# A change to a kernel

A Trainium2 kernel in raw Bass. Each change is traced through the code before it is run; then its result is given, and at the end why.

## The inputs

From the reference program:

~~~python
D_MODEL = 1024
BATCH = 1
SEQ = 256
DEPTH = 2
GRID_W = 64
CTX_LEN = 256
MLA_HEADS = 8
QK_NOPE = 64
QK_ROPE = 32
V_HEAD = 64
Q_LORA = 384
KV_LORA = 256
CONV_CH = 256
CONV_WIDTH = 31
SC_CH = 256
SC_WIDTH = 3
N_BRANCH = 3
D_FF = int(math.ceil(8 * D_MODEL / 3 / 256)) * 256
N_MOD = 6
ROPE_THETA = 10000.0
EPS = 1e-6
Q_BLOCK = 128
Q_A_END = Q_LORA
KV_A_END = Q_A_END + KV_LORA + QK_ROPE
GLU_END = KV_A_END + 2 * CONV_CH
SC_END = GLU_END + 3 * SC_CH
GATE_END = SC_END + N_BRANCH * D_MODEL
IN_COLS = GATE_END
kernel_name = 'hybrid_mla_conformer_shortconv_dit'
_drawn_inputs = setup_inputs
def setup_inputs(seed: int = 0) -> dict:
    key = jax.random.key(seed)
    ks = iter(jax.random.split(key, 32))
    def nrm(shape, scale):
        return jax.random.normal(next(ks), shape, jnp.float32) * scale
    def gain(shape):
        return 1.0 + nrm(shape, 0.02)
    return {
        'x': nrm((BATCH, SEQ, D_MODEL), 1.0),
        'c': nrm((BATCH, D_MODEL), 1.0),
        'ctx': nrm((BATCH, CTX_LEN, D_MODEL), 1.0),
        'c_ctx': nrm((D_MODEL,), 1.0),
        'w_mod': nrm((DEPTH, D_MODEL, N_MOD * D_MODEL), 0.5 * D_MODEL ** -0.5),
        'b_mod': nrm((DEPTH, N_MOD * D_MODEL), 0.01),
        'ln1_g': gain((DEPTH, D_MODEL)),
        'w_in': nrm((DEPTH, D_MODEL, IN_COLS), D_MODEL ** -0.5),
        'q_a_norm_g': gain((DEPTH, Q_LORA)),
        'w_q_b': nrm((DEPTH, Q_LORA, MLA_HEADS * (QK_NOPE + QK_ROPE)), Q_LORA ** -0.5),
        'kv_a_norm_g': gain((DEPTH, KV_LORA)),
        'w_kv_b': nrm((DEPTH, KV_LORA, MLA_HEADS * (QK_NOPE + V_HEAD)), KV_LORA ** -0.5),
        'w_mla_o': nrm((DEPTH, MLA_HEADS * V_HEAD, D_MODEL), (MLA_HEADS * V_HEAD) ** -0.5),
        'conv_dw': nrm((DEPTH, CONV_WIDTH, CONV_CH), CONV_WIDTH ** -0.5),
        'conv_dw_b': nrm((DEPTH, CONV_CH), 0.01),
        'conv_ln_g': gain((DEPTH, CONV_CH)),
        'conv_ln_b': nrm((DEPTH, CONV_CH), 0.01),
        'w_conv_o': nrm((DEPTH, CONV_CH, D_MODEL), CONV_CH ** -0.5),
        'sc_dw': nrm((DEPTH, SC_WIDTH, SC_CH), SC_WIDTH ** -0.5),
        'w_sc_o': nrm((DEPTH, SC_CH, D_MODEL), SC_CH ** -0.5),
        'w_o': nrm((DEPTH, D_MODEL, D_MODEL), D_MODEL ** -0.5),
        'ln2_g': gain((DEPTH, D_MODEL)),
        'w_ff1': nrm((DEPTH, D_MODEL, D_FF), D_MODEL ** -0.5),
        'w_ff3': nrm((DEPTH, D_MODEL, D_FF), D_MODEL ** -0.5),
        'w_ff2': nrm((DEPTH, D_FF, D_MODEL), D_FF ** -0.5),
        'final_g': gain((D_MODEL,)),
    }
def setup_inputs(seed=0):
    import zlib
    import numpy as np
    out = dict(_drawn_inputs(seed))
    spreads = {}
    factors = {'ctx': 4.631,
     'b_mod': 3.288,
     'ln1_g': 5.147,
     'q_a_norm_g': 27.337,
     'w_q_b': 2.718,
     'kv_a_norm_g': 26.359,
     'conv_dw_b': 64.0,
     'conv_ln_g': 200.0,
     'conv_ln_b': 200.0,
     'ln2_g': 21.222,
     'final_g': 23.082}
    for name, (base, spread) in spreads.items():
        noise = np.random.default_rng([zlib.crc32(name.encode()), seed]).standard_normal(out[name].shape)
        drawn = base * np.exp(spread * noise) if base else spread * noise
        out[name] = __import__('jax').numpy.asarray(drawn.astype(out[name].dtype))
    for name, factor in factors.items():
        out[name] = (out[name] * factor).astype(out[name].dtype)
    return out
~~~

## The kernel

This version passes the check below. Parts that the changes do not touch are left out, as marked.

~~~python
import math
from contextlib import ExitStack, contextmanager
import concourse.bass as bass
from concourse import mybir
D = 1024
SEQ = 256
DEPTH = 2
HEADS, NOPE, ROPE, VH = 8, 64, 32, 64
QL, KVL = 384, 256
CH = 256
TAPS, SC_TAPS = 31, 3
FF = 2816
GRID_W = 64
EPS = 1e-6
P = 128
DT = D // P
T = 2 * SEQ
# ... lines 18 to 22 left out
SCALE = (NOPE + ROPE) ** -0.5
# ... lines 24 to 28 left out
TURN = 16
STEPS = 8
STEP_AFTER = (5, 8, 11, 14)
BRANCH_FOLDS = [10, 11, 18, 19, 22, 23, 26, 27]
FF_VECTORS = [(0, 5, 2), (1, 0, 2), (1, 1, 2), (1, 2, 1), (1, 3, 1), (1, 4, 1), (1, 5, 1)]
# ... lines 34 to 42 left out
PART = DT // PARTS
LN1, LN2, QG, KVG, CB, LNG, LNB, CDW, SCW = 0, 8, 16, 19, 21, 23, 25, 27, 27 + 2 * TAPS
# ... lines 45 to 55 left out
AHEAD = 3
# ... lines 57 to 78 left out
    before = [(t, t.n, k) for t, k in steps]
    with eng.Fori(0, times) as i:
        for t, _, k in before:
# ... lines 82 to 88 left out
        self.bank, self.done, self.before, self.drained = bank, done, before, drained
class Place:
    def __init__(self):
        self.chunk, self.tiles, self.operand, self.unit, self.duo, self.square, self.added, self.heads, self.gates, self.mod = (Tally() for _ in range(10))
        self.turn = self.layers = self.fours = 0
# ... lines 94 to 99 left out
    def tile(self):
        b = self.ring % 4
        self.ring += 1
        before = self.uses[b].now()
        return Tile(b, self.tiles.next(), before, self.uses[b].next())
    @contextmanager
    def loop(self, eng, times, chunks=0, tiles=0, operands=0, units=0, duos=0, squares=0, heads=0, gates=0, mods=0, extra=()):
        self.ring = 0
        steps = [(self.chunk, chunks), (self.tiles, tiles), (self.operand, operands),
                 (self.unit, units), (self.duo, duos), (self.square, squares), (self.heads, heads), (self.gates, gates), (self.mod, mods), *extra]
        steps += [(u, (tiles - b + 3) // 4 if tiles > b else 0) for b, u in enumerate(self.uses)]
# ... lines 111 to 114 left out
def build(nc, x, c, ctx_in, c_ctx, w_mod, b_mod, ln1_g, w_in, q_a_norm_g, w_q_b, kv_a_norm_g,
# ... lines 116 to 120 left out
    with stack:
        def sb(name, shape, dt=F32):
            return stack.enter_context(nc.sbuf_tensor(name, shape, dt))
        def sem(name):
            return stack.enter_context(nc.semaphore(name))
        X = sb("X", [P, DT, T])
        Wraw = sb("Wraw", [P, SLOTS, SLOT])
        Whi = sb("Whi", [P, SLOTS, SLOT], F32R)
        Wlo = sb("Wlo", [P, SLOTS, SLOT], F32R)
        Hhi = sb("Hhi", [P, DT, T], F32R)
        Hlo = sb("Hlo", [P, DT, T], F32R)
        G = sb("G", [P, DT, T])
        Uhi = sb("Uhi", [P, 9, T], F32R)
        Ulo = sb("Ulo", [P, 9, T], F32R)
        QT, CT0, AT0, CO0, SO0 = 0, 3, 5, 0, 2
        ATT = sb("ATT", [P, 7 * T])
# ... lines 137 to 140 left out
        PR = sb("PR", [P, 2, T])
# ... lines 142 to 144 left out
        U = sb("U", [P, 2, 2, SEQ + 2 * PAD])
        ACC = sb("ACC", [P, 2, T])
        C = sb("C", [P, 2, 2, SEQ + 2])
        BG = sb("BG", [P, 2, T])
        V = sb("V", [P, 4, HEADS * VH])
        SQ, TG = V[:, 0:2, :], V[:, 2:4, :]
        SUM = sb("SUM", [P, T])
        ROOT = sb("ROOT", [P, T])
        RT = sb("RT", [P, 4])
        LINES = sb("LINES", [P, 2, D])
        GATE_ROW, GAIN_ROW = LINES[:, 0, :], LINES[:, 1, :]
        RSTD = sb("RSTD", [P, T])
        Z = sb("Z", [P, 2, T])
        TAB = sb("TAB", [P, 2, T])
        COS, SIN = TAB[:, 0, :], TAB[:, 1, :]
        IDN = sb("IDN", [P, P])
        ONES = sb("ONES", [P, P])
        ROWSEL = sb("ROWSEL", [P, 64])
        PAR = sb("PAR", [P, 4, P])
        XS = PAR[:, 3, P // 2:P // 2 + 12].rearrange("p (a n) -> p a n", a=3)
        MOD = sb("MOD", [P, DEPTH, NMOD * DT, 2])
        AV = sb("AV", [P, DT, 2])
        CTH = sb("CTH", [P, 16])
        CS = sb("CS", [P, 2, DT])
        CV = sb("CV", [P, DT, 32])
        WARM = sb("WARM", [P, 8])
        NM = sb("NM", [P, 2])
        RS = sb("RS", [P, 2])
        RR = sb("RR", [P, 2])
# ... lines 174 to 196 left out
        S = [stack.enter_context(nc.psum_tensor(f"scores{b}", [P, T], F32)) for b in range(2)]
        PT = stack.enter_context(nc.psum_tensor("probsT", [P, T], F32))
        PV = stack.enter_context(nc.psum_tensor("attended", [P, T], F32))
        BY_TOKEN = [(S[0], S[1]), (PT, PV)]
        XT = G[:, 0:4, :]
        def channel_block(i, j):
            return 2 * (i % 2) + j
        def down_order():
            return [(0, (18, 19)), (1, (18, 19)), (2, (18, 19)), (0, (20, 21)), (1, (20, 21)), (2, (20, 21)), (3, (18, 19, 20, 21))]
        x_in = [sem("x_in"), sem("ctx_in")]
        x_squared = sem("x_squared")
# ... lines 208 to 213 stand in the diff
        padded = sem("padded")
        raw_in = [sem(f"raw_in{b}") for b in range(SLOTS)]
        values_in = sem("values_in")
        fours_in = sem("fours_in")
        slot_free = sem("slot_free")
        hi_done = sem("hi_done")
        lo_done = [sem(f"lo_done{b}") for b in range(SLOTS)]
# ... lines 221 to 228 left out
        selector = sem("selector")
        mod_rows = sem("mod_rows")
        mod_cols = sem("mod_cols")
        mod_done = sem("mod_done")
        tile_done = sem("tile_done")
        drained = [sem(f"drained{b}") for b in range(4)]
        sq_done = sem("sq_done")
        sq_summed = sem("sq_summed")
        root_done = sem("root_done")
# ... lines 238 to 251 left out
        pool_step = sem("pool_step")
# ... lines 253 to 272 left out
        def parts(kind, slot):
# ... lines 274 to 280 left out
            if kind == "rope":
                both = Whi[:, slot, 0:DT * 2 * ROPE].rearrange("p (g e n) -> p g e n", g=DT, e=2)
                src = Wraw[:, slot, 0:DT * ROPE].rearrange("p (g n) -> p g n", g=DT)
                return [(src, both[:, :, 0, :], both[:, :, 1, :])]
# ... lines 285 to 293 left out
        def split_hi(act, at, kind):
# ... lines 295 to 305 left out
            if at.tiles.n:
                act.wait_ge(tile_done, at.tiles.now())
            for raw, hi, _ in parts(kind, slot):
# ... lines 309 to 311 left out
        def split_lo(eng, mine, at, kind):
            slot = at.chunk.n % SLOTS
            if slot % 2 == mine if at.split_by_slot else mine:
                eng.wait_ge(hi_done, at.chunk.now() + 1)
                for raw, hi, lo in parts(kind, slot):
                    last = eng.tensor_tensor(lo, raw, hi.bitcast(F32), ALU.subtract)
                last.then_inc(lo_done[slot], 1)
# ... lines 319 to 324 stand in the diff
            return Z[:, i // 2 % 2, half[i % 2]]
        def by_stream(ap, l):
            return ap.rearrange("p (s n) -> p s n", s=2)[:, 0:NS[l], :]
        def duos_of(l):
            return [(s * SEQ + q * P, 2 * s, 4 - 2 * s) for s in range(NS[l]) for q in range(2)]
        def stat_root(l, k):
            return k + 1 + (1 if l == 0 and k == 4 else 2 if l else 0) + 5 * l
        @block.sync
        def _(sp):
            at = Place()
            def load(w, row0, k, col, width):
# ... lines 336 to 341 left out
                sp.dma_start(Wraw[:, slot, 0:k * width].rearrange("p (k n) -> p k n", k=k),
                             w[row0:row0 + k * P, bass.ds(col, width)].rearrange(
# ... lines 344 to 384 left out
            for l in range(DEPTH):
# ... lines 386 to 471 left out
                def loaded():
# ... lines 473 to 476 left out
                    for n in range(len(FF_FOLDS)):
                        if sent == (3 if n < MSLOTS else min(FF_FOLDS[n - MSLOTS] + 7, LAST_FF)):
                            of, v, _ = FF_VECTORS[n // STEPS]
# ... lines 480 to 496 left out
            for b, h, src, ready, n in ((0, 0, 0, out_scaled, 1), (0, 1, 1, out_scaled, 2),
                                        (1, 0, 4, out_ready, 1), (1, 1, 3, out_scaled, 3)):
                sp.wait_ge(ready, n)
                sp.dma_start(out[0, b * P:(b + 1) * P, h * T:(h + 1) * T], X[:, src, :]).then_inc(stored, 16)
            sp.wait_ge(stored, 64)
        @block.gpsimd
        def _(pool):
            at = Place()
            step = Tally()
            def mark(ins):
                ins.then_inc(pool_step, 1)
                return step.next()
            v = mark(pool.memset(IDN[:, :], 0.0))
            pool.memset(CV[:, :, :], 0.0).then_inc(consts, 1)
            pool.memset(ONES[:, :], 1.0).then_inc(consts, 1)
            mark(pool.memset(ROWSEL[:, :], 0.0))
            pool.wait_ge(pool_step, v)
            pool.affine_select(out=IDN[:, :], in_=IDN[:, :], compare_op=ALU.not_equal, fill=1.0,
                               base=0, pattern=[[-1, P]], channel_multiplier=1).then_inc(consts, 1)
            pool.wait_ge(pool_step, step.now())
            pool.memset(ROWSEL[:, 31:32], 1.0).then_inc(selector, 1)
            def clear_sum(roots):
                if roots:
                    pool.wait_ge(root_done, roots)
                v = mark(pool.memset(SUM[:, :], 0.0))
                pool.wait_ge(pool_step, v)
            def add_square(n):
                slot = at.square.n % 2
                if at.added.n:
                    pool.wait_ge(sq_summed, at.added.n)
                pool.wait_ge(sq_done, at.square.n + 1)
                pool.tensor_tensor(SUM[:, 0:n], SUM[:, 0:n], SQ[:, slot, 0:n], ALU.add).then_inc(sq_summed, 1)
                at.square.next()
                at.added.next()
            def add_halves():
                for s in range(2):
                    look()
                    slot = at.square.n % 2
                    pool.wait_ge(sq_summed, at.added.n)
                    pool.wait_ge(sq_done, at.square.n + 1)
                    pool.tensor_tensor(SUM[:, half[s]], SUM[:, half[s]], SQ[:, slot, half[s]],
                                       ALU.add).then_inc(sq_summed, 1)
                    at.square.n += 2
                    at.added.next()
            def look(kind="plain"):
                split_lo(pool, 0, at, kind)
            for _ in range(AHEAD):
# ... lines 544 to 548 left out
            for l in range(DEPTH):
                TQ = NS[l] * SEQ
                nxt = ahead(projection_kinds(l), HEAD_KINDS)
                def step_in():
                    look(next(nxt))
                clear_sum(stat_root(l, 0))
                if l == 0:
                    next(nxt)
                for _ in range(5 if l else 4):
                    step_in()
                at.square.n += 2
                for _ in range(2):
                    add_square(TQ)
                    step_in()
                at.square.next()
                for _ in range(9):
                    step_in()
# ... lines 566 to 580 left out
                clear_sum(stat_root(l, 2))
# ... lines 582 to 586 left out
                else:
                    look()
                    at.square.next()
                for g, n in enumerate(FF_GROUPS if l == 0 else []):
                    last = g == len(FF_GROUPS) - 1
                    with at.loop(pool, n // 2, chunks=4):
                        for _ in range(4):
                            look()
                    if last:
                        clear_sum(stat_root(l, 4))
# ... lines 597 to 600 left out
                    else:
                        with at.loop(pool, 2, chunks=4):
                            for _ in range(4):
                                look()
        @block.scalar
        def _(act):
# ... lines 607 to 609 left out
            def copy_out(dst, n=T, func=ACT.Copy, scale=1.0, m=P):
                t = at.tile()
                act.wait_ge(tile_done, t.done)
                act.activation(dst, banks[t.bank][0:m, 0:n], func, scale=scale).then_inc(drained[t.bank], 1)
                return t
            def square(src, n, i, count):
                slot = at.square.n % 2
                if i >= 2:
                    act.wait_ge(sq_summed, at.added.n + i - 1)
                if i == count - 1 and count > 2:
                    at.added.n += count - 1
                act.activation(SQ[:, slot, 0:n], src, ACT.Square).then_inc(sq_done, 1)
                at.square.next()
            def root(n, width):
                t = at.tile()
# ... lines 625 to 630 stand in the diff
                act.activation(WARM[:, w:w + 1], ONES[:, 0:1], ACT.Sqrt)
            def mod_row(part=None):
                n = P if part is not None else T if at.turn == PARTS else T // 2
                if at.turn == PARTS:
                    act.wait_ge(mod_used, TURN)
                elif part is None:
                    act.wait_ge(summed, at.turn - PARTS)
                else:
                    act.wait_ge(first_used, part + 1)
                if at.turn:
                    act.wait_ge(mod_cols, at.turn)
                act.activation(ROW[:, 0:n], S[0][:, 0:n], ACT.Copy).then_inc(mod_rows, 1)
                at.turn += 1
            def operand(dst, src, z=True, scale=1.0):
# ... lines 645 to 647 left out
                act.activation(dst, src, ACT.Copy, scale=scale).then_inc(op_hi, 1)
                at.operand.next()
            def normed_h(l, mod, n_streams, blocks=range(DT)):
                for k in blocks:
                    for s in range(n_streams):
                        at.z += 1
                        act.wait_ge(z_done, at.z)
                        last = act.activation(Hhi[:, k, half[s]], Z[:, k % 2, half[s]], ACT.Identity,
                                              bias=MOD[:, l, mod * DT + k, s:s + 1])
# ... lines 657 to 662 left out
            for row, v in ((LN1, ln1_g), (LN2, ln2_g), (QG, q_a_norm_g), (KVG, kv_a_norm_g),
# ... lines 664 to 671 left out
            for _ in range(2 * DT):
# ... lines 673 to 675 left out
            for i in range(4):
# ... lines 677 to 679 left out
                act.activation(flat((SQ, Z)[i % 2]), flat(G[:, 2 * i:2 * i + 2, :]), ACT.Square,
                               accum_out=XS[:, 0, i:i + 1]).then_inc(x_squared, 1)
            act.wait_ge(x_squared, 4)
            act.activation(XS[:, 1, :], XS[:, 0, :], ACT.Sqrt, bias=EPS, scale=1.0 / D).then_inc(root_done, 1)
            act.wait_ge(drained[cond.bank], cond.drained)
            act.activation(CTH[:, :], PAR[:, 3, CVEC:CVEC + 2 * DT], ACT.Tanh, scale=0.5).then_inc(cond_tanh, 1)
            act.wait_ge(x_spread, 1)
            act.activation(RSTD[:, :], PV[:, :], ACT.Copy).then_inc(x_norm, 1)
# ... lines 688 to 691 left out
            for l in range(DEPTH):
# ... lines 693 to 702 left out
                def step_in():
                    look(next(nxt))
                for j in range(2):
                    if l or j:
                        step_in()
                    t = at.tile()
                    act.wait_ge(tile_done, t.done)
                    square(banks[t.bank][:, :], T, j, 2)
                step_in()
                copy_out(TG[:, 0, 0:TQ], TQ, ACT.Tanh, 0.5)
                step_in()
                at.tile()
                step_in()
# ... lines 716 to 736 stand in the diff
                    act.wait_ge(drained[glu[j].bank], glu[j].drained)
                    copy_out(TG[:, j, 0:TQ], TQ)
                product = []
                for j in range(2):
                    step_in()
                    product.append(at.tile())
                for j in range(2):
                    step_in()
# ... lines 745 to 753 left out
                def queries_out(t):
                    act.wait_ge(tile_done, t.done)
                    act.activation(Qb[0:NOPE, 0, 0:TQ], banks[t.bank][0:NOPE, 0:TQ], ACT.Copy,
                                   scale=SCALE).then_inc(q_nope, 1)
                    act.activation(Qb[0:NOPE, 1, 0:TQ], banks[t.bank][NOPE:2 * NOPE, 0:TQ], ACT.Copy,
                                   scale=SCALE).then_inc(drained[t.bank], 1)
                def gate_out(t, m):
                    act.wait_ge(tile_done, t.done)
                    act.activation(G[:, m, 0:TQ], banks[t.bank][:, 0:TQ], ACT.Tanh, scale=0.5).then_inc(drained[t.bank], 1)
# ... lines 763 to 772 left out
                def pair(p):
                    last, looks = p == PAIRS - 1, iter(pair_looks(p))
                    at.ring = 0
                    def exps(d):
                        kt = duos[d][2]
                        for h in range(2):
# ... lines 779 to 781 left out
                            act.activation(PR[:, h, 0:kt * P], S[h][:, 0:kt * P], ACT.Exp, bias=NM[:, h:h + 1],
                                           accum_out=RS[:, h:h + 1]).then_inc(exp_done, 1)
                    def copies(d, heads=range(2)):
                        kt = duos[d][2]
                        for h in heads:
# ... lines 787 to 789 left out
                            act.activation(PTs[:, h, 0:kt * P], PT[:, 0:kt * P], ACT.Copy).then_inc(turned_copied, 1)
# ... lines 791 to 811 left out
                    act.activation(Uhi[:, p + AT0, 0:TQ], PV[:, 0:TQ], ACT.Copy).then_inc(op_hi, 1)
# ... lines 813 to 861 left out
                def merged_out(i):
                    for k in (2 * i, 2 * i + 1):
                        if k == DT - 1:
                            act.wait_ge(tile_done, at.tiles.now() - 2)
# ... lines 866 to 877 left out
                def seam(next_l, mod):
                    def half_square(t, m, s):
                        slot = at.square.n % 2
                        act.wait_ge(drained[t.bank], t.drained)
                        if s == 0:
                            act.wait_ge(sq_summed, at.added.n + m - 1)
                        act.activation(SQ[:, slot, half[s]], X[:, m, half[s]], ACT.Square).then_inc(sq_done, 1)
                        at.square.next()
                    def half_root(s):
                        t = at.tile()
                        act.wait_ge(tile_done, t.done)
                        act.activation(ROOT[:, half[s]], banks[t.bank][:, half[s]], ACT.Sqrt, bias=EPS,
                                       scale=1.0 / D).then_inc(root_done, 1)
                    def half_h(k, s):
                        at.z += 1
                        act.wait_ge(z_done, at.z)
                        act.activation(Hhi[:, k, half[s]], z_part(k), ACT.Identity,
                                       bias=MOD[:, next_l, mod * DT + k, s:s + 1]).then_inc(op_hi, 1)
# ... lines 896 to 925 left out
                if l:
# ... lines 927 to 931 left out
                    for i in range(FF_PAIRS + 1):
                        if i < FF_PAIRS:
                            for j in range(2):
# ... lines 935 to 937 left out
                                act.activation(TG[:, j, 0:TQ], banks[t.bank][:, 0:TQ], ACT.Tanh,
                                               scale=0.5).then_inc(gate_tanh, 1)
# ... lines 940 to 961 left out
                for g, n in enumerate(FF_GROUPS):
                    last = g == len(FF_GROUPS) - 1
                    def hidden(i):
                        for j in range(2):
# ... lines 966 to 968 left out
                            act.activation(TG[:, j, 0:TQ], banks[t.bank][:, 0:TQ], ACT.Tanh,
                                           scale=0.5).then_inc(gate_tanh, 1)
# ... lines 971 to 996 left out
            for b in range(2):
# ... lines 998 to 1004 left out
                act.activation(RT[:, b:b + 1], XS[:, 0, 2 * b + 1:2 * b + 2], ACT.Sqrt,
                               bias=XS[:, 1, b:b + 1]).then_inc(root_done, 1)
            act.wait_ge(fin_gain, 1)
            act.wait_ge(fin_root, 2)
            act.activation(X[:, 4, :], X[:, 4, :], ACT.Copy, scale=RT[:, 3:4]).then_inc(out_ready, 1)
        @block.vector
        def _(dve):
# ... lines 1012 to 1014 left out
            def mark(ins):
                ins.then_inc(dve_step, 1)
                return step.next()
# ... lines 1018 to 1031 left out
            def mod_add_part(part):
                at.turn += 1
                dve.wait_ge(mod_cols, at.turn)
                here = slice(part * PART, (part + 1) * PART)
                for s in range(2):
                    last = dve.tensor_tensor(
                        MOD[:, 0, 0:TURN, s].rearrange("p (h k) -> p h k", h=2)[:, :, here],
                        PT[:, 0:P].rearrange("p (h k r) -> p h k r", h=2, k=PART)[:, :, :, s],
                        PAR[:, 2, 0:TURN].rearrange("p (h k) -> p h k", h=2)[:, :, here], add)
                last.then_inc(mod_done, 1)
# ... lines 1042 to 1063 left out
            def mod_add_vector(l, v, streams):
                at.turn += 1
                dve.wait_ge(mod_cols, at.turn)
                a = l * NMOD * DT
                for s in range(streams):
                    last = dve.tensor_tensor(
                        MOD[:, l, v * DT:(v + 1) * DT, s].rearrange("p (j b) -> p b j", b=2),
                        PT[:, 0:T // 2].rearrange("p (b j r) -> p b j r", b=2, j=4)[:, :, :, s],
                        PAR[:, 2, a + v * DT:a + (v + 1) * DT].rearrange("p (j b) -> p b j", b=2), add)
                last.then_inc(mod_done, 1)
            def mod_add(l, turn):
                at.turn += 1
                dve.wait_ge(mod_cols, at.turn)
                first = turn * TURN
                for s in range(2):
                    last = dve.tensor_tensor(
                        MOD[:, l, first:first + TURN, s].rearrange("p (j c) -> p c j", c=4),
                        PT[:, :].rearrange("p (c j r) -> p c j r", c=4, j=4)[:, :, :, s],
                        PAR[:, 2, first + l * NMOD * DT:first + l * NMOD * DT + TURN].rearrange("p (j c) -> p c j", c=4), add)
                last.then_inc(mod_done, 1)
            def take_root(n, roots, t=None):
                t = t or at.tile()
                settle()
# ... lines 1087 to 1092 stand in the diff
                    ins = [dve.scalar_tensor_tensor(dst, src, scale, hi.bitcast(F32), mult, sub)]
                elif shift is not None:
                    ins = [dve.scalar_tensor_tensor(dst[:, h], src[:, h], b, hi[:, h].bitcast(F32), add, sub)
                           for h, b in shift]
                else:
                    ins = [dve.tensor_tensor(dst, src, hi.bitcast(F32), sub)]
                ins[-1].then_inc(op_lo, 1)
                at.operand.next()
            def gains(l, mod, gain, n_streams, a=0, b=DT):
                settle()
                dve.wait_ge(mod_done, at.turn)
                for s in range(n_streams):
                    mark(dve.scalar_tensor_tensor(AV[:, a:b, s], MOD[:, l, (mod + 1) * DT + a:(mod + 1) * DT + b, s], 1.0,
                                                  PAR[:, l, gain + a:gain + b], add, mult))
            def normed_h(l, mod, n_streams, a=0, b=DT):
# ... lines 1108 to 1111 left out
                for k in range(a, b):
                    settle()
                    for s in range(n_streams):
                        dve.scalar_tensor_tensor(Z[:, k % 2, half[s]], X[:, k, half[s]], AV[:, k, s:s + 1],
                                                 RSTD[:, half[s]], mult, mult).then_inc(z_done, 1)
# ... lines 1117 to 1119 left out
            def seam(residual, look, l, mod, gain):
                def half_root(s, roots):
                    t = at.tile()
                    settle()
                    dve.wait_ge(root_done, roots)
                    dve.reciprocal(RSTD[:, half[s]], ROOT[:, half[s]]).then_inc(drained[t.bank], 1)
                    through(t)
                def half_low(k, s):
                    low(Hlo[:, k, half[s]], z_part(k), Hhi[:, k, half[s]],
                        shift=[(slice(None), MOD[:, l, mod * DT + k, s:s + 1])])
                def half_h(s, between):
                    settle()
                    made = at.operand.now()
                    for k in range(DT):
                        if k >= 4:
                            dve.wait_ge(op_lo, made + k - 3)
                        dve.scalar_tensor_tensor(z_part(k), X[:, k, half[s]], AV[:, k, s:s + 1],
                                                 RSTD[:, half[s]], mult, mult).then_inc(z_done, 1)
# ... lines 1138 to 1143 left out
                roots = stat_root(0, 4) if mod else stat_root(1, 0)
                at.square.n += DT + 2
                residual(WHOLE, 0)
                look()
                residual(WHOLE + 1, 0)
                gains(l, mod, gain, 2)
                half_root(0, roots - 1)
# ... lines 1151 to 1163 stand in the diff
                low_part(tiles - 1)
            def keep_raw(k, n):
                t = full()
                dve.wait_ge(sq_done, at.square.next())
                dve.tensor_copy(G[:, k, 0:n], banks[t.bank][:, 0:n]).then_inc(drained[t.bank], 1)
            dve.wait_ge(consts, 3)
            for i in range(2 * DT):
# ... lines 1171 to 1173 left out
                if i == ROOT_AFTER:
                    dve.wait_ge(root_done, 1)
                    mark(dve.reciprocal(XS[:, 2, :], XS[:, 1, :]))
                    after_all()
                    for j in range(4):
                        last = dve.tensor_scalar(ROOT[:, j * P:(j + 1) * P], IDN[:, :], XS[:, 2, j:j + 1], None, mult)
                    last.then_inc(x_diag, 1)
            t = full()
            dve.tensor_copy(PAR[:, 3, 0:CVEC + 2 * DT], banks[t.bank][:, 0:CVEC + 2 * DT]).then_inc(
                drained[t.bank], 1)
            t = full()
            for b, n in enumerate((ROWS, ROWS, 2 * NMOD * DT)):
                last = dve.tensor_copy(PAR[:, b, 0:n], banks[t.bank][:, b * P:b * P + n])
# ... lines 1187 to 1190 left out
            mark(dve.scalar_tensor_tensor(CSf, CTH[:, :], 1.0, PAR[:, 3, CVEC:CVEC + 2 * DT], add, mult))
# ... lines 1192 to 1199 left out
            for l in range(DEPTH):
# ... lines 1201 to 1211 left out
                def step_in():
                    look(next(nxt))
                for j in range(2):
                    if l or j:
                        step_in()
                    keep_raw(j, T)
                step_in()
                tanh_g = [at.tile()]
                step_in()
# ... lines 1221 to 1224 left out
                mark(dve.tensor_copy(a, banks[t.bank][ROPE:2 * ROPE, :]))
                after_all()
                dve.tensor_tensor(b, banks[t.bank][0:ROPE, :], a, add).then_inc(drained[t.bank], 1)
                through(t)
                mark(dve.stream_shuffle(a, b, SWAP))
                after_all()
                mark(dve.tensor_tensor(b, b, COS[0:ROPE, :], mult))
                mark(dve.tensor_tensor(a, a, SIN[0:ROPE, :], mult))
                after_all()
                mark(dve.tensor_tensor(KR, a, b, add))
# ... lines 1235 to 1254 stand in the diff
                                             by_stream(banks[t.bank][:, :], l), add, mult).then_inc(
                                                 drained[t.bank], 1)
                through(t)
                def tap(w, start):
                    for j in range(2):
                        dve.wait_ge(dve_step, step.now() - 1)
                        mark(dve.scalar_tensor_tensor(
                            by_stream(ACC[:, j, :], l), U[:, j, 0:NS[l], bass.ds(start, SEQ)],
                            PAR[:, l, bass.ds(w + j, 1)], by_stream(ACC[:, j, :], l), mult, add))
                for j in range(2):
                    mark(dve.tensor_scalar(by_stream(ACC[:, j, :], l), U[:, j, 0:NS[l], 0:SEQ],
                                           PAR[:, l, CDW + j:CDW + j + 1], None, mult))
                gates = []
                for j in range(2):
                    step_in()
                    gates.append(at.tile())
                    tap(CDW + 2 * (j + 1), j + 1)
                for j in range(2):
                    step_in()
# ... lines 1274 to 1278 left out
                for w in range(SC_TAPS):
                    for j in range(2):
                        wt = PAR[:, l, SCW + 2 * w + j:SCW + 2 * w + j + 1]
                        src, acc = C[:, j, 0:NS[l], w:w + SEQ], by_stream(Z[:, j, :], l)
                        if w == 0:
                            mark(dve.tensor_scalar(acc, src, wt, None, mult))
                        else:
                            dve.wait_ge(dve_step, step.now() - 1)
                            mark(dve.scalar_tensor_tensor(acc, src, wt, acc, mult, add))
                for j in range(2):
                    step_in()
# ... lines 1290 to 1292 left out
                    mark(dve.tensor_tensor(BG[:, j, 0:TQ], BG[:, j, 0:TQ], Z[:, j, 0:TQ], mult))
                if l == 0:
                    dve.wait_ge(mod_rows, at.turn + 1)
                after_all()
                for h in range(2):
                    mark(dve.tensor_copy(Kb[64:96, h, :], KR))
                duos = duos_of(l)
                def rope_products():
# ... lines 1301 to 1304 left out
                    mark(dve.scalar_tensor_tensor(Z[:, 0, 0:TQ], banks[t.bank][:, 0:TQ], SCALE, COS[:, 0:TQ], mult, mult))
                    dve.stream_shuffle(Z[:, 1, 0:TQ], banks[t.bank][:, 0:TQ], SWAP).then_inc(drained[t.bank], 1)
                    through(t)
                    mark(dve.scalar_tensor_tensor(Z[:, 1, 0:TQ], Z[:, 1, 0:TQ], SCALE, SIN[:, 0:TQ], mult, mult))
# ... lines 1309 to 1475 left out
                for j in range(WHOLE if l == 0 else DT):
                    if j == 0:
                        look_and_fold()
                        if l == 0:
                            dve.wait_ge(mod_done, at.turn)
# ... lines 1481 to 1527 left out
                for g, n in enumerate(FF_GROUPS):
# ... lines 1529 to 1534 left out
                    def tile_over():
                        if looked - 2 in FF_SUMS:
                            mod_add_vector(*FF_VECTORS[FF_SUMS.index(looked - 2)])
                            dve.wait_ge(mod_done, at.turn)
# ... lines 1539 to 1570 left out
            def token_sum(b):
                dve.wait_ge(fin_sq, 2 * b + 1)
                dve.tensor_scalar(XS[:, 1, b:b + 1], XS[:, 0, 2 * b:2 * b + 1], EPS, None, add).then_inc(fin_sum, 1)
            def token_root(b):
                dve.wait_ge(root_done, roots + b + 1)
                dve.reciprocal(RT[:, 2 + b:3 + b], RT[:, b:b + 1]).then_inc(fin_root, 1)
# ... lines 1577 to 1598 left out
        def _(pe):
# ... lines 1600 to 1622 left out
            def normed(k):
                return Hhi[:, k, :], Hlo[:, k, :]
# ... lines 1625 to 1635 left out
            def tile_of(m, k, ops, o0, n, ready=None, width=None):
                _, last = gemm(chunk(), width or m, 0, m, k, ops, o0, n, ready)
                last.then_inc(tile_done, 1)
            def tiles_together(slots, ns, ready, before={}, inside={}, ops=normed):
                tiles = [new_tile() for _ in slots]
# ... lines 1641 to 1667 left out
            def seam_tiles(k, ops, ready):
                slots = [chunk() for _ in range(2)]
                squares, added = at.square.n, at.added.n
                def half_total(t, s):
                    pe.wait_ge(sq_summed, added + DT - 1 + s)
                    pe.matmul(banks[t.bank][:, half[s]], ONES[:, :], SUM[:, half[s]], start=True, stop=False)
                    pe.wait_ge(sq_done, squares + DT + 2 * s)
# ... lines 1675 to 1687 left out
            def staggered_tiles(ready, context_total, third_whole):
                slots = [chunk() for _ in range(2)]
                tiles = [new_tile() for _ in range(2)]
# ... lines 1691 to 1714 left out
                else:
                    half_product(tiles[2], slots[2], DT, H, 0, 0, DT - 1, ready)
                    together(1, slots[:2], tiles[:2])
                    half_product(tiles[2], slots[2], DT, H, 0, DT - 1, DT, ready).then_inc(tile_done, 1)
# ... lines 1719 to 1728 left out
            def opening(ready):
                slots = [chunk() for _ in range(AHEAD)]
                tiles = [new_tile() for _ in range(AHEAD)]
                def high(j, some=range(AHEAD)):
                    pe.wait_ge(op_hi, ready + j + 1)
                    for q in some:
                        w, dst = slice(j * P, (j + 1) * P), banks[tiles[q].bank][:, :]
                        pe.matmul(dst, Whi[:, slots[q], w], Hhi[:, j, :], start=j == 0, stop=False)
                        pe.matmul(dst, Wlo[:, slots[q], w], Hhi[:, j, :], start=False, stop=False)
                def low(j, some=range(AHEAD)):
                    pe.wait_ge(op_lo, ready + j + 1)
                    for q in some:
                        last = pe.matmul(banks[tiles[q].bank][:, :], Whi[:, slots[q], j * P:(j + 1) * P], Hlo[:, j, :],
# ... lines 1742 to 1775 left out
            def first_tiles(ns, ready, before={}, inside={}, ops=normed):
                slots = [chunk() for _ in ns]
                tiles_together(slots, ns, ready, before, inside, ops)
            def total(n, count):
                t, last = new_tile(), (at.square.n - 1) % 2
                if count > 2:
                    at.added.n += count - 1
                    pe.wait_ge(sq_summed, at.added.n)
                    pe.matmul(banks[t.bank][:, 0:n], ONES[:, :], SUM[:, 0:n], start=True, stop=False)
                else:
                    pe.wait_ge(sq_done, at.square.n - 1)
                    pe.matmul(banks[t.bank][:, 0:n], ONES[:, :], SQ[:, 1 - last, 0:n], start=True, stop=False)
# ... lines 1788 to 1793 stand in the diff
                for _ in range(2):
                    m, n = at.mod.n % MSLOTS, at.mod.n
                    pe.wait_ge(mod_in[m], 16 * (n // MSLOTS + 1))
                    raw.append(mod_slot(m, "projection"))
                    at.mod.next()
                for j in range(4):
                    last = pe.matmul(S[0][32 * j:32 * (j + 1), :], CV[:, k, :],
                                     raw[j // 2][:, (j % 2) * T:(j % 2 + 1) * T], start=k == 0, stop=k == STEPS - 1)
                    if j % 2:
                        last.then_inc(mod_used, 1)
            def over_inputs(streams, acc):
                n = T // 2
                pe.wait_ge(mod_rows, at.turn)
                for s in range(streams):
                    for j in range(4):
                        last = pe.matmul(S[0][32 * j:32 * (j + 1), 0:n], ROWSEL[:, 31 - s:63 - s],
# ... lines 1810 to 1817 left out
            def first_steps(part):
                if part:
                    pe.wait_ge(mod_rows, part)
                for k in range(STEPS):
# ... lines 1822 to 1824 left out
                    for j in range(4):
                        last = pe.matmul(S[0][32 * j:32 * (j + 1), 0:P], CV[:, k, :], raw[:, j * P:(j + 1) * P],
# ... lines 1827 to 1834 left out
            def gate_row():
                pe.wait_ge(mod_done, at.turn)
# ... lines 1837 to 1842 left out
            def down_product(q, slot, u, f):
                b, h = divmod(q, 2)
                tokens, dst, w = slice(b * P, (b + 1) * P), BY_TOKEN[b][h][:, :], slice(h * T, (h + 1) * T)
# ... lines 1846 to 1848 left out
            def mod_turn(blocks=4):
                if at.turn:
                    pe.wait_ge(mod_done, at.turn)
                at.turn += 1
                pe.wait_ge(mod_rows, at.turn)
                for f in range(blocks):
                    last = pe.transpose(PT[:, f * P:(f + 1) * P], ROW[:, f * P:(f + 1) * P], IDN[:, :])
                last.then_inc(mod_cols, 1)
            pe.wait_ge(consts, 3)
            pe.wait_ge(selector, 1)
            def keep_busy(n):
                for _ in range(n):
                    pe.matmul(S[1][:, 0:P], ONES[:, :], ONES[:, :], start=True, stop=True)
            keep_busy(WARMING)
            for i in range(2 * DT):
# ... lines 1864 to 1867 left out
                for j in range(2):
                    src = G[:, 4 * g + 2 * j + k // 4, (k % 4) * P:(k % 4 + 1) * P]
                    last = pe.transpose(banks[t.bank][:, j * P:(j + 1) * P], src, IDN[:, :])
# ... lines 1871 to 1876 left out
            for j in range(4):
                last = pe.matmul(PV[:, j * P:(j + 1) * P], ONES[:, :], ROOT[:, j * P:(j + 1) * P], start=True, stop=True)
# ... lines 1879 to 1890 left out
            for l in range(DEPTH):
# ... lines 1892 to 1901 left out
                at.square.n += 2
                def projection(n):
                    nonlocal seen
                    tile_of(P, DT, H, 0, n, o)
                    if l == 0 and seen in STEP_AFTER:
                        if seen == STEP_AFTER[0]:
                            pe.wait_ge(mod_rows, at.turn)
                        mod_step()
                        mod_step()
                    seen += 1
                if l:
                    slot, t = chunk(), new_tile()
                    for j in range(DT):
# ... lines 1915 to 1928 stand in the diff
                    last.then_inc(tile_done, 1)
                    return t
                def query_tile(slot, what):
                    wq = [w[:, slot, what * 3 * P:(what + 1) * 3 * P].rearrange("p (k n) -> p k n", k=3)
                          for w in (Whi, Wlo)]
                    t = new_tile()
                    split_product(banks[t.bank][:, 0:TQ], 3,
                                  lambda k: (wq[0][:, k, :], wq[1][:, k, :],
                                             Uhi[:, QT + k, 0:TQ], Ulo[:, QT + k, 0:TQ])).then_inc(tile_done, 1)
# ... lines 1938 to 1945 left out
                for tt in range(4):
                    t, cols = new_tile(), slice(tt * P, (tt + 1) * P)
                    split_product(banks[t.bank][:, :], 2,
                                  lambda k: (Uhi[:, CT0 + k, cols], Ulo[:, CT0 + k, cols],
# ... lines 1950 to 1955 left out
                def gate_parts(*ends):
                    slot, t, j = chunk(), new_tile(), 0
                    for end in ends:
                        for j in range(j, end):
                            w, dst = slice(j * P, (j + 1) * P), banks[t.bank][:, 0:TQ]
# ... lines 1961 to 1964 left out
                        if end == DT:
                            last.then_inc(tile_done, 1)
                        yield
                def scores(d, h):
# ... lines 1969 to 1978 left out
                    pe.matmul(S[h][:, 0:kt * P], Qb[0:NOPE + ROPE, h, col:col + P],
                              Kb[0:NOPE + ROPE, h, k0 * P:(k0 + kt) * P], start=True, stop=True).then_inc(qk_done, 1)
                def turn(d, h):
# ... lines 1982 to 1984 left out
                    for k in range(duos[d][2]):
                        last = pe.transpose(PT[:, k * P:(k + 1) * P], PR[:, h, k * P:(k + 1) * P], IDN[:, :])
# ... lines 1987 to 2042 left out
                def mla(ready=None):
                    slot = chunk()
                    tiles = [new_tile() for _ in range(2)]
# ... lines 2046 to 2191 left out
~~~

## The check

Each version is built for the chip and then run in the instruction-level simulator with its race detector on. The run must end, and the outputs must be finite and agree with the reference within bounds. A version can fail by a data race, a semaphore race, a deadlock, NaN or inf, wrong values, a read of memory that it has not written, or a refusal by the build. The simulator fills memory that was never written with NaN and refuses most reads of bytes that still belong to an earlier tile. The race detector takes semaphore waits and drains, with what follows from them, as order. Queue order serves between TensorE's matmuls and transposes, except in the row-tile case below; on another engine it does not order a compute instruction's write after an earlier compute instruction's read, whatever the distance. It also counts as data races, when nothing orders them, two engines on one PSUM bank and 32-partition quadrant, reads included; two matmuls from different row tiles of one tiling mode into one bank and quadrant; and two Pool instructions in which different Q7 cores both read or both write the same 16 partitions, the cores being counted from each operand's start partition. A wait on an engine's compute instruction covers its earlier compute instructions. Most reads of SBUF or PSUM bytes last written under another tensor's name are refused, padding included.

## Change 1, to the kernel above

~~~diff
--- before.py
+++ after.py
@@ -208,6 +208,9 @@
         x_diag = sem("x_diag")
         x_spread = sem("x_spread")
         x_norm = sem("x_norm")
+        stat_sum = sem("stat_sum")
+        inverse_done = sem("inverse_done")
+        stat_spread = sem("stat_spread")
         shared_in = sem("shared_in")
         vec_in = sem("vec_in")
         consts = sem("consts")
@@ -319,6 +322,10 @@
             at.chunk.next()
         def merged(k):
             return (Uhi[:, SO0 + k, :], Ulo[:, SO0 + k, :]) if k < DT - 1 else (Hhi[:, k, :], Hlo[:, k, :])
+        def packed(what, n):
+            a = what * P
+            return slice(a, a + n // 4), slice(2 * P + a, 2 * P + a + n // 4)
+        SPREAD = [PV, PT]
         NS = [2, 1]
         half = [slice(s * SEQ, (s + 1) * SEQ) for s in range(2)]
         def z_part(i):
@@ -625,6 +632,10 @@
                 act.wait_ge(tile_done, t.done)
                 act.activation(ROOT[:, 0:n], banks[t.bank][:, 0:n], ACT.Sqrt, bias=EPS,
                                scale=1.0 / width).then_inc(root_done, 1)
+            def packed_root(l, what, n, width):
+                here, _ = packed(what, n)
+                act.wait_ge(stat_sum, 2 * l + what + 1)
+                act.activation(ROOT[:, here], S[1][:, here], ACT.Sqrt, bias=EPS, scale=1.0 / width).then_inc(root_done, 1)
             warmed = iter(range(8))
             def load_sqrt():
                 w = next(warmed)
@@ -716,21 +727,23 @@
                 for j in range(3):
                     t = at.tile()
                     if j == 0:
-                        root(T, KVL)
+                        packed_root(l, 0, T, KVL)
                     act.wait_ge(tile_done, t.done)
                     square(banks[t.bank][:, 0:TQ], TQ, j, 3)
                     if j < 2:
                         step_in()
                 step_in()
                 copy_out(TG[:, 1, 0:TQ], TQ, ACT.Tanh, 0.5)
-                root(TQ, QL)
+                packed_root(l, 1, TQ, QL)
                 for k in range(2):
                     operand(Uhi[:, CT0 + k, :], Z[:, k % 2, :])
+                step_in()
                 for k in range(3):
                     operand(Uhi[:, QT + k, 0:TQ], Z[:, k % 2, 0:TQ])
                 glu = []
                 for j in range(2):
-                    step_in()
+                    if j:
+                        step_in()
                     glu.append(at.tile())
                 for j in range(2):
                     step_in()
@@ -1087,6 +1100,10 @@
                 dve.wait_ge(root_done, roots)
                 dve.reciprocal(RSTD[:, 0:n], ROOT[:, 0:n]).then_inc(drained[t.bank], 1)
                 through(t)
+            def packed_inverse(l, what, n):
+                here, to = packed(what, n)
+                dve.wait_ge(root_done, stat_root(l, 1 + what))
+                dve.reciprocal(ROOT[:, to], ROOT[:, here]).then_inc(inverse_done, 1)
             def low(dst, src, hi, scale=None, shift=None):
                 dve.wait_ge(op_hi, at.operand.now() + 1)
                 if scale is not None:
@@ -1151,13 +1168,14 @@
                 half_h(0, {0: lambda: residual(WHOLE, 1), 1: lambda: residual(WHOLE + 1, 1), 2: look})
                 half_root(1, roots)
                 half_h(1, {})
-            def normed(l, n, tiles, raw0, to, gain):
+            def normed(l, n, tiles, raw0, to, gain, what):
                 def low_part(k):
                     low(Ulo[:, to + k, 0:n], Z[:, k % 2, 0:n], Uhi[:, to + k, 0:n])
+                dve.wait_ge(stat_spread, 2 * l + what + 1)
                 for k in range(tiles):
                     settle()
                     dve.scalar_tensor_tensor(Z[:, k % 2, 0:n], G[:, raw0 + k, 0:n],
-                                             PAR[:, l, gain + k:gain + k + 1], RSTD[:, 0:n],
+                                             PAR[:, l, gain + k:gain + k + 1], SPREAD[what][:, 0:n],
                                              mult, mult).then_inc(z_done, 1)
                     if k:
                         low_part(k - 1)
@@ -1235,20 +1253,21 @@
                 step_in()
                 keep_raw(2, TQ)
                 step_in()
-                of_keys = at.tile()
                 keep_raw(3, TQ)
                 step_in()
-                take_root(T, stat_root(l, 1), of_keys)
+                packed_inverse(l, 0, T)
                 keep_raw(4, TQ)
                 step_in()
                 tanh_g.append(at.tile())
-                normed(l, T, 2, 0, CT0, KVG)
-                take_root(TQ, stat_root(l, 2))
-                normed(l, TQ, 3, 2, QT, QG)
+                normed(l, T, 2, 0, CT0, KVG, 0)
+                packed_inverse(l, 1, TQ)
+                step_in()
+                normed(l, TQ, 3, 2, QT, QG, 1)
                 if l == 0:
                     dve.wait_ge(padded, 2)
                 for j in range(2):
-                    step_in()
+                    if j:
+                        step_in()
                     t = full()
                     dve.wait_ge(drained[tanh_g[j].bank], tanh_g[j].drained)
                     dve.scalar_tensor_tensor(U[:, j, 0:NS[l], PAD:PAD + SEQ], by_stream(TG[:, j, :], l), 1.0,
@@ -1788,6 +1807,33 @@
                 pe.wait_ge(sq_done, at.square.n)
                 pe.matmul(banks[t.bank][:, 0:n], ONES[:, :], SQ[:, last, 0:n],
                           start=False, stop=True).then_inc(tile_done, 1)
+            def packed_total(what, n, count):
+                here, _ = packed(what, n)
+                c, last = n // 4, (at.square.n - 1) % 2
+                if count > 2:
+                    at.added.n += count - 1
+                    pe.wait_ge(sq_summed, at.added.n)
+                    first = SUM
+                else:
+                    pe.wait_ge(sq_done, at.square.n - 1)
+                    first = SQ[:, 1 - last, :]
+                for src, end in ((first, False), (SQ[:, last, :], True)):
+                    if end:
+                        pe.wait_ge(sq_done, at.square.n)
+                    for g in range(4):
+                        ins = pe.matmul(S[1][32 * g:32 * (g + 1), here], ONES[:, 0:32], src[:, g * c:(g + 1) * c],
+                                        start=not end, stop=end)
+                ins.then_inc(stat_sum, 1)
+            def spread(l, what, n):
+                _, at_inverse = packed(what, n)
+                c = n // 4
+                pe.wait_ge(inverse_done, 2 * l + what + 1)
+                if what:
+                    pe.wait_ge(mod_done, at.turn)
+                for g in range(4):
+                    ins = pe.matmul(SPREAD[what][:, g * c:(g + 1) * c], ONES[32 * g:32 * g + 1, :],
+                                    ROOT[32 * g:32 * g + 1, at_inverse], start=True, stop=True)
+                ins.then_inc(stat_spread, 1)
             def mod_step():
                 k = at.mod.n // 2
                 raw = []
@@ -1915,14 +1961,17 @@
                         last = rotation(slot, t, j, o)
                     last.then_inc(tile_done, 1)
                 projection(TQ)
-                total(T, 2)
+                packed_total(0, T, 2)
                 for _ in range(2):
                     projection(TQ)
+                spread(l, 0, T)
                 at.square.n += 3
                 projection(TQ)
-                total(TQ, 3)
-                for _ in range(8):
+                packed_total(1, TQ, 3)
+                for i in range(8):
                     projection(TQ)
+                    if i == 0:
+                        spread(l, 1, TQ)
                 at.operand.n += DT + 5
                 def keys_tile():
                     t, last = gemm(chunk(), P, 0, P, 2, O, CT0, T)
~~~

### Trace

1. The diff, hunk by hunk.
- Hunk 1: new semaphores `stat_sum`, `inverse_done`, `stat_spread`.
- Hunk 2: `packed(what, n)` gives two column slices; `SPREAD = [PV, PT]`, both PSUM.
- Hunk 3: ScalarE `packed_root` reads `S[1][:, here]`, writes `ROOT[:, here]`, increments `root_done`.
- Hunk 4: ScalarE replaces two `root` calls (each took a ring tile) and moves one `step_in()` ahead of the `QT` operands.
- Hunk 5: VectorE `packed_inverse` reads `ROOT[:, here]`, writes `ROOT[:, to]`.
- Hunk 6: VectorE `normed` waits on `stat_spread` and reads `SPREAD[what]` in place of `RSTD`.
- Hunk 7: VectorE drops `of_keys` and two `take_root` calls, and moves one `step_in()`.
- Hunk 8: TensorE `packed_total` (8 matmuls into `S[1]`) and `spread` (4 matmuls into `PV` or `PT`).
- Hunk 9: TensorE calls these in place of two `total` calls.

2. Slices. `a = what * P`.
- what 0, n=512: here 0:128, to 256:384.
- what 1, l=0, n=512: here 128:256, to 384:512.
- what 1, l=1, n=256: here 128:192, to 384:448.

All lie inside `ROOT` and `S[1]`, both `[P, T]` with T=512. `S[1]`, `PV` and `PT` are each 512 fp32 per partition, one 2 KiB bank. No new tensor is allocated.

3. Ring tile counts. Do the engines still agree on `at.tile()`? TensorE loses two `new_tile()` calls (inside `total`). ScalarE loses two (`t = at.tile()` in `root`). VectorE loses `of_keys = at.tile()` and the `t or at.tile()` of the second `take_root`. Each engine loses two, at the same positions, so the bank numbering stays aligned. The waits that go with them: `tile_done` in `root`, replaced by `stat_sum`; the `drained` increment in `take_root`, whose ring use is gone; `settle()` and `through(t)`, whose bodies are left out.

4. Semaphore values. `stat_sum`, `inverse_done` and `stat_spread` each rise once per call, in the order (l, what) = (0,0), (0,1), (1,0), (1,1), giving 1, 2, 3, 4. Every wait is `2 * l + what + 1`: 1, 2, 3, 4. `packed_root` increments `root_done` once, as `root` did. `stat_root(0,1)=2` and `stat_root(0,2)=3`; one increment comes from the prologue Sqrt, so the two roots of layer 0 are increments 2 and 3. Each semaphore has one incrementing engine, so no wait can be met by the wrong increment.

5. `packed_total` accumulation. For g=0..3 the output is `S[1][32g:32g+32, here]`, with `ONES[:, 0:32]` stationary (128 rows) and c moving columns. Could one `start=True` clear another group's bits? The Trainium skill, PSUM — Partial Sum Buffer, states that a first matmul clears the bank only on the quadrants it writes, and groups in different quadrants are independent. Group g starts in quadrant g in the first pass and ends there in the second. All operands start at SBUF partition 0, so these are column tiles of one row tile, each on its own quadrant. Quadrant g ends up holding the sums for tokens g·c to (g+1)·c, repeated on 32 partitions.

6. Does `packed_total(1)` write `S[1]` while ScalarE reads it for what 0? The chain: `packed_root(0)` increments `root_done`; `dve.wait_ge(root_done, stat_root(l, 1 + what))` precedes the reciprocal, which increments `inverse_done`; `spread(l, 0, T)` does `pe.wait_ge(inverse_done, 1)` before `packed_total(1, TQ, 3)` is issued. That wait orders the write after the read. The earlier `keep_busy` writes to `S[1]` are TensorE instructions and are covered by the `stat_sum` wait. The layer 0 attention readers of `S[1]` and their waits are partly left out.

7. `ROOT` writers before readers. `packed_root` writes all 128 partitions of `here` under the name `ROOT`; `packed_inverse` reads them after the `root_done` wait and writes `to`, disjoint from `here`; `spread` reads partitions 0, 32, 64, 96 of `to` after `inverse_done`. Every byte read has been written. The prologue matmul that read `ROOT` is covered by `act.wait_ge(stat_sum, 1)`, since that increment sits on a later TensorE instruction.

8. `spread`, run for l=0, what=0, c=128.
- g=0: out `PV[:, 0:128]`, stationary `ONES[0:1, :]`, moving `ROOT[0:1, 256:384]`.
- g=1: out `PV[:, 128:256]`, `ONES[32:33, :]`, `ROOT[32:33, 256:384]`.
- g=2: out `PV[:, 256:384]`, operands at partition 64.
- g=3: out `PV[:, 384:512]`, operands at partition 96.

Each has K=1 and M=128. The values are right: row 32g holds the inverses for tokens g·128 onward. Operand legality: the Trainium skill, TensorE: Matmul & The Clock Gate, says the row tile position follows from the start partition of the two SBUF operands and must be 0, 32, 64 or 96. All four starts are in that list and match between the operands, so the positions are legal. It also follows that the four matmuls sit in four different row tiles of one tiling mode.

9. Are those four writes ordered against each other? The destination is all 128 partitions of the single bank `PV`, so every matmul touches all four quadrants of that bank. The loop body is only `ins = pe.matmul(...)`; `ins.then_inc(stat_spread, 1)` comes after the loop, and no `pe.wait_ge` stands between g and g+1. The Trainium skill, PSUM — Partial Sum Buffer, warns that different row tiles cannot access one bank at the same time, that software must synchronise them, and that disjoint columns of a bank and quadrant still collide. The check says queue order serves between TensorE's matmuls and transposes except in the row-tile case, and counts two matmuls from different row tiles of one tiling mode into one bank and quadrant, when nothing orders them, as a data race. The pair g=0, g=1 meets that description on every schedule.

10. Is that point reached? Before it TensorE waits on `sq_done` and `inverse_done` ≥ 1. ScalarE squares two tiles, reaches j=0, and waits on `stat_sum` 1, which TensorE gives after the first query projection. VectorE reaches `packed_inverse(l, 0, T)` after `keep_raw(3, TQ)` and a `step_in()`. Those depend on the tiles of the first two query projections and on chunk splits in the same order as the old `take_root`. No cycle appears in the printed lines; the slot-release lines are left out.

11. Remaining places. `normed` has one PSUM input (`SPREAD[what]`), with `G` and the pointer scalar in SBUF, which is legal for VectorE. For `PV` in layer 0, the ScalarE copy into `RSTD` precedes `packed_root` on ScalarE, and the `root_done` to `inverse_done` chain covers it. For `PT`, `pe.wait_ge(mod_done, at.turn)` covers the earlier VectorE reads. Later `mod_turn` or attention writes to `PT` and `PV` against the reads in `normed` depend on `op_lo` waits that are left out. `spread(l, 1, TQ)` repeats the step 9 pattern into `PT`, later.

12. Weighing. Counts, slices and accumulation close. The first certain fault is the four row-tile matmuls of `spread(0, 0, T)` into the one bank `PV` with nothing between them. Possible later hazards on `PT` rank below it. The forecast is a data race, a PSUM bank conflict across row tiles.

Verdict before the run: it fails with a data race (chance of passing: 7 in 100).

### Result

The version failed with a data race.

~~~text
PsumBankConflict: PSUM bank conflict (core 0): PE WRITE(attended) and the earlier PE WRITE(attended) both use PSUM bank 7, partitions 0-31, and nothing orders them: the earlier instruction is PE instruction #383 and engine PE is only synchronized with PE instructions through #354. PSUM collision: two Tensor Engine matmuls from different row tiles (stationary operands at SBUF partitions 0 and 32, tiling mode 32x128) write the same PSUM bank quadrant (partitions 0-127 and 0-127) without ordering. The PE array runs different row tiles of one tiling mode concurrently; on trn2 this is NRT error 1004 (PSUM_COLLISION) at 4 or more fp32 columns per matmul and silently wrong sums at 1-2 columns.
Prior Instruction I-6408 :  PE Matmult wait:S[inverse_done]>=1 out=[dt.float32@attended_set:[[512, 128], [1, 128]]] in=[dt.float32@ROOT_set+256:[[512, 1], [1, 128]], dt.float32@ONES_set:[[128, 1], [1, 128]]] start_tensor_calc=True stop_tensor_calc=True tile_size=(32, 128) tile_position=(0, 0) 
Current Instruction I-6409 :  PE Matmult out=[dt.float32@attended_set+128:[[512, 128], [1, 128]]] in=[dt.float32@ROOT_set+16640:[[512, 1], [1, 128]], dt.float32@ONES_set+4096:[[128, 1], [1, 128]]] start_tensor_calc=True stop_tensor_calc=True tile_size=(32, 128) tile_position=(32, 0) 
~~~

## Trying a fix

Step 9 found this fault: instructions I-6408 and I-6409 are g=0 and g=1 of `spread(0, 0, T)`, at row positions 0 and 32, both writing `attended`. A repair must order each write after the previous one completes, in `PV` and likewise in `PT`, and rescale the count that `normed` awaits.

~~~diff
--- before.py
+++ after.py
@@ -1172,5 +1172,5 @@
                 def low_part(k):
                     low(Ulo[:, to + k, 0:n], Z[:, k % 2, 0:n], Uhi[:, to + k, 0:n])
-                dve.wait_ge(stat_spread, 2 * l + what + 1)
+                dve.wait_ge(stat_spread, 4 * (2 * l + what + 1))
                 for k in range(tiles):
                     settle()
@@ -1832,7 +1832,8 @@
                     pe.wait_ge(mod_done, at.turn)
                 for g in range(4):
-                    ins = pe.matmul(SPREAD[what][:, g * c:(g + 1) * c], ONES[32 * g:32 * g + 1, :],
-                                    ROOT[32 * g:32 * g + 1, at_inverse], start=True, stop=True)
-                ins.then_inc(stat_spread, 1)
+                    if g:
+                        pe.wait_ge(stat_spread, 4 * (2 * l + what) + g)
+                    pe.matmul(SPREAD[what][:, g * c:(g + 1) * c], ONES[32 * g:32 * g + 1, :],
+                              ROOT[32 * g:32 * g + 1, at_inverse], start=True, stop=True).then_inc(stat_spread, 1)
             def mod_step():
                 k = at.mod.n // 2
~~~

Each matmul after g=0 waits for the previous one's increment, so no two row tiles overlap in either bank. The four calls end at 4, 8, 12 and 16, which are the counts `normed` awaits, and TensorE waits only on increments it has already issued. The remaining risk is a hidden second fault in `PT`, `PV`, `Z` or the moved `step_in()` calls, whose left-out guards likely still hold. Chance of passing: 77 in 100.

The patched version passed the check.

The run confirms that the three waits in each `spread` call and the rescaled wait in `normed` satisfy the check; the patched version was not run on a chip. The patch cures the fault, since each wait orders writes of different row tiles to one bank. It gives up the overlap of the four matmuls. The sentence before the diff that a repair must order each write is too strict: writes to separate banks, or matmuls in one row tile, would also avoid this fault. The count in `normed` needs rescaling only because each matmul now increments `stat_spread`. The printed code shows no other place to mend. The forecast's guess about left-out guards drew no report.

## Why change 1 failed

The deciding rule stands in the message and in the Trainium skill, PSUM — Partial Sum Buffer: different row tiles must not write one bank and quadrant at once, and software must order them. That page reports error 1004 from 4 fp32 columns per matmul; these write 128, so a chip would raise it too. Before the change `total` used all 128 partitions of `ONES` and of `SUM` or `SQ`: one row tile, where queue order serves.

The trace in hindsight. Steps 8 and 9 decided it, and both hold. Steps 3, 6, 10 and 11 rested partly on left-out lines (`settle()`, `through(t)`, attention readers of `S[1]`, slot release, `op_lo` waits). The failing run reached `spread(0, 0, T)`, which settles step 10. The second fault named, `spread(l, 1, TQ)` into `PT`, was not reported, as the first one stopped the run; the patched version mends it in the same loop. The doubts about later writes to `PT`, `PV` and `S[1]` raised no report in the patched version, which settles them for the checker only.

To carry over. When matmuls slice their SBUF operands at different start partitions (0, 32, 64, 96), and so run in different row tiles of one tiling mode, check whether their outputs share a PSUM bank and quadrant. If they do, disjoint columns and queue order do not protect them. They need an order between them, such as a semaphore wait, or outputs that do not share a bank and quadrant, or a single row tile.
